# A change to a kernel

A Trainium2 kernel in raw Bass. Each change is traced through the code before it is run; then its result is given, and at the end why.

## The inputs

From the reference program:

~~~python
D_MODEL = 1024
BATCH = 1
SEQ = 256
DEPTH = 2
RET_HEAD_DIM = 128
RET_WIDTH = D_MODEL // 2
RET_HEADS = RET_WIDTH // RET_HEAD_DIM
HGRN_HEAD_DIM = 128
HGRN_WIDTH = D_MODEL - RET_WIDTH
HGRN_HEADS = HGRN_WIDTH // HGRN_HEAD_DIM
MIX_WIDTH = RET_WIDTH + HGRN_WIDTH
IN_WIDTHS = [RET_WIDTH] * 4 + [HGRN_WIDTH] * 5
IN_COLS = sum(IN_WIDTHS)
RET_CHUNK = 128
HGRN_CHUNK = 64
ROPE_BASE = 10000.0
N_EXPERTS = 16
CAPACITY_FACTOR = 2
EXPERT_FF = 1024
NORM_EPS = 1e-6
GRID_W = 64
CTX_LEN = 256
N_MIXERS = 2
N_POOL_GROUPS = 4
POOL_WINDOWS = (2, 4, 8, 16)
POOL_GROUP_DIM = D_MODEL // N_POOL_GROUPS
HEAD_DIM = 128
N_Q_HEADS = D_MODEL // HEAD_DIM
N_KV_HEADS = 2
Q_PER_KV = N_Q_HEADS // N_KV_HEADS
QKV_DIM = (N_Q_HEADS + 2 * N_KV_HEADS) * HEAD_DIM
ROPE_THETA = 10000.0
Q_BLOCK = 128
D_FF = 4 * D_MODEL
N_MOD = 6
EPS = 1e-6
N_POOL_LAYERS = (DEPTH + 1) // 2
N_ATTN_LAYERS = DEPTH // 2
_drawn_inputs = setup_inputs
def setup_inputs(seed=0):
    out = dict(first_inputs(seed))
    for name, value in second_inputs(seed + 1).items():
        if name != "x":
            out[name + "_2"] = value
    return out
def setup_inputs(seed=0):
    import zlib
    import numpy as np
    out = dict(_drawn_inputs(seed))
    spreads = {}
    factors = {'ret_norm_g': 3.622,
     'hgrn_norm_g': 3.33,
     'lower_bounds': 7.72,
     'norm2_g': 2.814,
     'final_norm_g': 2.946,
     'g_mix_pre_2': 3.313,
     'g_mlp_post_2': 2.847,
     'g_q_2': 8.0,
     'g_k_2': 8.0,
     'g_mix_post_2': 5.041,
     'pool_scale_2': 2.768}
    for name, (base, spread) in spreads.items():
        noise = np.random.default_rng([zlib.crc32(name.encode()), seed]).standard_normal(out[name].shape)
        drawn = base * np.exp(spread * noise) if base else spread * noise
        out[name] = __import__('jax').numpy.asarray(drawn.astype(out[name].dtype))
    for name, factor in factors.items():
        out[name] = (out[name] * factor).astype(out[name].dtype)
    return out
~~~

## The kernel

This version passes the check below. Parts that the changes do not touch are left out, as marked.

~~~python
import itertools
from contextlib import ExitStack
import numpy as np
import concourse.bass as bass
from concourse import mybir
ALU = mybir.AluOpType
ACT = mybir.ActivationFunctionType
F32 = mybir.dt.float32
F32R = mybir.dt.float32r
BF16 = mybir.dt.bfloat16
U8 = mybir.dt.uint8
U32 = mybir.dt.uint32
# ... lines 13 to 17 left out
NT = S // P
# ... lines 19 to 27 left out
NQ, NKV = 8, 2
# ... lines 29 to 34 left out
GRID_W = 64
SLOT = 4096
RING1 = 7
RING2 = 4
LATE = RING1 + 2
EARLY = RING1 + 3
LEVELS = (1, 2, 4, 8, 16, 32, 64)
COLS = {}
_n = 0
for _name, _w in (("norm1_g", 16), ("norm2_g", 16), ("ret_g", 8), ("hgrn_g", 8), ("lower", 8),
                  ("b_ada", 96), ("g_mix_pre", 16), ("g_mix_post", 16), ("g_mlp_pre", 16),
                  ("g_mlp_post", 16), ("c", 8), ("c_ctx", 8)):
    COLS[_name] = (_n, _n + _w)
    _n += _w
NCOLS = _n
CONSTS = {}
_n = 0
for _name, _w in (("ident", P), ("cos", NT * P), ("sin", NT * P), ("decay", H4 * 3 * P),
                  ("sel", 2), ("token", NT), ("delta", NEXP)):
    CONSTS[_name] = (_n, _n + _w)
    _n += _w
NCONST = _n
RQ, RK, RV, RG, HQ, HFF, HFB, HI, HG = range(9)
PROJECTIONS = (RQ, RK, HFF, HFB, HQ, RV, HI, RG, HG)
EARLY_AFTER = tuple((kind, t) for kind in (RV, HI, RG, HG) for t in range(2))
# ... lines 60 to 67 stand in the diff
SPREADS = ((0, 0, GROUP, 6), (0, GROUP, NEXP, 7), (1, 0, NEXP, 6))
CTX_UNITS = 8
CTX_MID = ({3: "pool", **{6 + n: n for n in range(8)}},
           {**{3 + n: 8 + n for n in range(8)}, 13: "kv"})
HIDDEN_BANKS = (0, 1, 6, 7)
X_ORDER = (0, 1, 2, 3, 6, 7, 4, 5)
SPLITS = len(PROJECTIONS) + 2
RV_ROWS, HI_ROWS, RG_ROWS, HG_ROWS, OUT_0, OUT_1 = range(SPLITS - 6, SPLITS)
def build_program(nc, x, cols, w_in, w_out, w_router, w_gate, w_up, w_down, final_g, ctx_x, w_ada,
                  w_pool, pool_scale, w_qkv, g_qk, w_o, w_mlp_in, w_mlp_out, consts, masks,
                  bands, rope2, saved, out):
    es = ExitStack()
    at = [640]
    here = {}
    def place(name, shape, dtype=F32, where=None):
        size = int(np.prod(shape[1:])) * (1 if dtype == U8 else 2 if dtype == BF16 else 4)
        offset = at[0] if where is None else here[where]
        here[name] = offset
        if where is None:
            at[0] += (size + 31) // 32 * 32
        return nc.alloc_sbuf_tensor_at(name, list(shape), dtype, offset=offset)
    ring = place("ring", [P, RING1, SLOT])
    ident_all = place("consts_sb", [P, NCONST])
    col = place("cols_sb", [P, NCOLS])
    mods = place("mods", [P, DEPTH, NMOD * KC, 2])
# ... lines 93 to 194 left out
    qst = place("q_stat", [P, 3, NT * NQ])
# ... lines 196 to 221 left out
    qT2 = place("qT2", [P, NQ, S])
# ... lines 223 to 225 left out
    oT = place("oT", [P, NQ, S], where="x_full")
# ... lines 227 to 242 left out
    landed = [S_(f"landed{i}") for i in range(RING1 + 4)]
# ... lines 244 to 253 left out
    items, free_at, count = {}, {}, [0, [0] * (RING1 + 4), [0] * (RING1 + 4)]
    def item(name, slot, dmas):
        count[1][slot] += 16 * dmas
        items[name] = (slot, count[0], count[1][slot])
        free_at[name] = count[2][slot]
        count[0] += 1
        count[2][slot] = count[0]
    rounded_free = []
    for layer in range(DEPTH):
        rounded_free.append(count[2][4:6])
        a, b, c, d = sorted(range(4), key=lambda slot: count[2][slot])
        early = iter(ADA_EARLY[layer])
        for n, kind in enumerate(PROJECTIONS):
            if (kind, 0) in EARLY_AFTER:
                item(("ada", *next(early)), d, 1)
            item(("mix", layer, n), (a, b, c, d, a, b, c, a, b)[n], 1)
            if (kind, 1) in EARLY_AFTER:
                item(("ada", *next(early)), d, 1)
        rounded = [4 + (SPLITS * layer + j) % 2 for j in (OUT_0, OUT_1)]
        own = RING1 - 1
        for n in range(2):
            item(("w_out", layer, n), (c, a)[n], 1)
            count[2][rounded[n]] = count[0]
        for piece, slot in zip(ADA_REST[layer], (b, d)):
            item(("ada", *piece), slot, 1)
        slots = itertools.chain((rounded[0], c, RING1, RING1 + 1, own, EARLY, a, b, d, rounded[1],
                                 LATE),
                                itertools.cycle((c, rounded[0], own, a, b, d, rounded[1])))
        for e in range(NEXP):
            for n in (0, 2):
                for part, slot in enumerate(sorted(itertools.islice(slots, 2))):
                    item(("moe", layer, e, n + part), slot, 2 if (e, n) == (0, 0) else 1)
            for n in (4, 5):
                item(("moe", layer, e, n), next(slots), 1)
            if e in CTX_MID[layer]:
                item(("ctx", CTX_MID[layer][e]), next(slots), 1)
    def block2_first(layer):
        return [("mix2", 0, 0)] if layer == 0 else [("mix2", 1, n) for n in (2, 0, 1, 3, 4)]
    order2 = sorted(range(RING2), key=lambda slot: count[2][slot])
    assert count[2][order2[1]] < count[0] - 1 and count[2][order2[2]] < count[0]
# ... lines 294 to 300 stand in the diff
            item(last_pieces[3], next(ring2), 1)
        for n in range(16):
            item(("mlp", layer, n), next(ring2), 1)
    def wait_landed(pe, name):
        slot, _, value = items[name]
        pe.wait_ge(landed[slot], value)
        return slot_of(slot)
    def slot_of(slot):
        if slot in (LATE, EARLY):
            return (late, early_late)[slot - LATE][:, :]
        return ring[:, slot, :] if slot < RING1 else extra[:, slot - RING1, :]
    def pair_of(low, high):
        assert high < LATE
        return ring[:, low:high + 1:high - low, :] if low < RING1 else extra[:, :, :]
    filled, frees, where_is, read_by = [0] * 8, [0] * 8, {}, {}
    def take(pe, name, bank, readers=1):
        if frees[bank]:
            pe.wait_ge(bank_free[bank], frees[bank])
        frees[bank] += readers
        read_by[name] = (bank_free[bank], frees[bank])
        where_is[name] = (bank, None, None)
        return psum[bank]
    def fill(ins, name):
        bank = where_is[name][0]
        filled[bank] += 1
# ... lines 326 to 334 left out
    def freed(eng, name):
        eng.wait_ge(*read_by[name])
# ... lines 337 to 383 left out
    def _(pe):
# ... lines 385 to 408 left out
        def product(ps, left, right, first, last):
# ... lines 410 to 412 left out
            return mm(ps, ll, rh, start=False, stop=last, skip_group_check=True)
        def ada_item(piece, bank):
            tag = ("ada", *piece)
            w = wait_landed(pe, tag).rearrange("p (c n) -> p c n", c=KC)
            if piece == (0, 0):
                pe.wait_ge(S_("silu_c_ready"), 2)
            ps = take(pe, ("row", *piece), bank)
            for k in range(2):
                for g in range(4):
                    ins = mm(ps[32 * g:32 * g + 32, :], cT[:, 2 * g + k, :], w[:, 2 * g + k, :],
                             start=k == 0, stop=k == 1)
            fill_and_release(ins, ("row", *piece), tag)
# ... lines 425 to 437 left out
        for l in range(DEPTH):
# ... lines 439 to 574 left out
            def early_ada():
# ... lines 576 to 578 left out
                ada_item(ADA_EARLY[l][k], 6)
                early_done[0] += 1
            def rest_ada(k):
                ada_item(ADA_REST[l][k], 2)
            def rest_columns(k):
                ada_columns(("rest", l), ADA_REST[l], k, 3)
            for n, kind in enumerate(PROJECTIONS):
# ... lines 586 to 628 left out
            def logits(t):
                for b in range(2):
                    freed(pe, ("x2", l, t, b))
                name = ("logit", l, t)
                ps = take(pe, name, 4 + t)
                pe.wait_ge(S_("router_landed"), 16 * (l + 1))
                for c in range(KC):
                    ins = mm(ps[:, 0:NEXP], xT[:, c, t * P:(t + 1) * P], wr[:, c, :],
                             start=c == 0, stop=c == KC - 1)
                fill(ins, name)
            amid = {3: lambda: turn_rows(0), 7: lambda: logits(0)}
            first, second = range(KC // 2), range(KC // 2, KC)
            names = [("w_out", l, 0, t) for t in range(NT)]
            out_0 = len(PROJECTIONS)
            rows_times(take(pe, names[0], 0), 0, out_0, 1, chunks=first)
            turn_mixed(1, lambda t: freed(pe, ("hgrn_o", l, t)))
            rows_times(take(pe, names[1], 1), 1, out_0, None, chunks=first)
            fill(rows_times(psum[0], 0, out_0, 1, chunks=second), names[0])
            fill_and_release(rows_times(psum[1], 1, out_0, None, chunks=second), names[1],
                             ("w_out", l, 0))
            for t in range(NT):
                name = ("w_out", l, 1, t)
                ins = rows_times(take(pe, name, t), t, out_0 + 1, None, amid if t else {})
                if t == NT - 1:
                    fill_and_release(ins, name, ("w_out", l, 1))
# ... lines 654 to 670 stand in the diff
                what, first, end, bank = SPREADS[part]
                ps = take(pe, name, bank)
                ins = mm(ps[:, first * CAP:end * CAP], ones[0:NEXP, :],
                         spread[:, what, first:end, :].rearrange("e a b -> e (a b)"),
                         start=True, stop=True)
                fill(ins, name)
            def gather(g, half):
                if (g, half) == (0, 0):
                    for t in range(NT):
                        xs_ready(t)
                    freed(pe, ("spread", l, 0))
                elif (g, half) == (1, 0):
                    freed(pe, ("spread", l, 1))
                name = ("xe", l, g, half)
                ps = take(pe, name, 4 + half)
                for k in range(4):
                    c = 4 * half + k
                    for t in range(NT):
                        ins = mm(ps[:, k * ROWS:(k + 1) * ROWS], xs[:, t, c * P:(c + 1) * P],
                                 onehot[:, t, g * ROWS:(g + 1) * ROWS], start=t == 0,
                                 stop=t == NT - 1)
                fill(ins, name)
            def turn_gates(g, half):
                if (g, half) == (0, 0):
# ... lines 695 to 744 left out
            def down(e):
# ... lines 746 to 748 left out
                if i == 0:
                    banks = [take(pe, name, half) for half, name in enumerate(names)]
# ... lines 751 to 1015 left out
        def last_columns(k, bank, rows_=ada_s):
            ada_columns(("last", k), ADA_LAST[k:k + 1], 0, bank, rows_)
        ada_item(ADA_LAST[0], 2)
# ... lines 1019 to 1033 left out
        last_columns(0, 3)
# ... lines 1035 to 1055 left out
        def project(t, n, name, bank, it, last):
# ... lines 1057 to 1061 left out
            if last:
# ... lines 1063 to 1081 left out
                    ins = turn(ps[:, at_:at_ + P], kv[:, t, 0, g * P:(g + 1) * P], ident)
            fill(ins, "kT")
        ada_item(ADA_LAST[1], 1)
        turn_tile(0)
        last_columns(1, 1)
        pe.wait_ge(S_("out_added"), out_done[1] + 8)
        post_rows("rows_mix1", 4)
        for t in range(NT):
            for b in range(2):
                freed(pe, ("xa", t, b))
            project(t, 2, ("kv", t), 6 + t, ("mix2", 1, 2), t == NT - 1)
            project(t, 0, ("q", 0, t), 2 + t, ("mix2", 1, 0), t == NT - 1)
            if t == 0:
                turn_tile(1)
            else:
                turn_keys()
            project(t, 1, ("q", 1, t), 4 + t, ("mix2", 1, 1), t == NT - 1)
        def turn_queries(pair, bank):
            pe.wait_ge(S_("q_rot_ready"), 3 + pair // 2)
            name = ("qT", pair)
            ps = take(pe, name, bank)
            for head in (2 * pair, 2 * pair + 1):
                for t in range(NT):
                    at_ = (head % 2) * S + t * P
                    ins = turn(ps[:, at_:at_ + P], qr[:, t, head * P:(head + 1) * P], ident)
# ... lines 1107 to 1112 stand in the diff
        def scores(u):
            head, t = divmod(u, NT)
            name = ("s", u)
            ps = take(pe, name, (0, 1, 6, 7)[u % 4])
            ins = mm(ps[:, :], qT2[:, head, t * P:(t + 1) * P], kT2[:, head // 4, :],
                     start=True, stop=True)
            fill(ins, name)
        def turn_probs(u):
            name = ("pT", u)
            pe.wait_ge(S_("prob_ready"), u + 1)
            ps = take(pe, name, 2 + u % 2)
            for j in range(4):
                ins = turn(ps[:, j * P:(j + 1) * P], pr[:, u % 2, j * P:(j + 1) * P], ident)
            fill(ins, name)
        def values(head):
            name = ("o", head)
            freed(pe, ("pT", 2 * head))
            freed(pe, ("pT", 2 * head + 1))
            ps = take(pe, name, 4 + head % 2)
            g = head // 4
            for j in range(4):
                left = (kv[:, j, 1, g * P:(g + 1) * P] if j < NT
                        else cv[:, j - NT, g * P:(g + 1) * P])
                ins = mm(ps[:, 0:S], left, prT[:, j, :], start=j == 0, stop=j == 3)
            fill(ins, name)
        scores(0)
        scores(1)
        for u in range(NQ * NT):
            if u == 1:
                for pair in (2, 3):
                    turn_queries(pair, 2 + pair)
            if u + 2 == NQ:
                for pair in (2, 3):
# ... lines 1146 to 1154 stand in the diff
        for t in range(NT):
            for n in range(2):
                it = ("mix2", 1, 3 + n)
                w = wait_landed(pe, it).rearrange("p (c n) -> p c n", c=KC)
                name = ("wo", n, t)
                ps = take(pe, name, 6 - 2 * t + n, readers=2)
                for c in range(KC):
                    if c >= NQ - 2:
                        freed(pe, ("o", c))
                    ins = mm(ps[:, :], oT[:, c, t * P:(t + 1) * P], w[:, c, :], start=c == 0,
                             stop=c == KC - 1)
                if t == NT - 1:
                    fill_and_release(ins, name, it)
                else:
                    fill(ins, name)
            if t == 0:
                post_rows("rows_mlp1", 2)
        ada_item(ADA_LAST[2], 0)
        ada_item(ADA_LAST[3], 1)
        last_columns(2, 2)
        transposes("xm1", lambda t: xs2[:, t, :], xs2_ready, first=4)
        last_columns(3, 3, ada_t)
        mlp(1)
    @block.scalar
    def _(act):
# ... lines 1180 to 1234 left out
        def exp_and_silu():
            expect("lower_shifted")
            f(lb[:, 2, :, :], lb[:, 2, :, :], ACT.Exp).then_inc(S_("lower_exp"), 1)
            for i, name in enumerate(("c", "c_ctx")):
                f(cT[:, :, i], C(name), ACT.Silu).then_inc(S_("silu_c_ready"), 1)
        def ada_row(piece, rows_=ada_s):
            name = ("row", *piece)
            ps = full(act, name)
            free(f(rows_[:, :], ps[:, :], ACT.Copy), name)
# ... lines 1244 to 1251 left out
        for l in range(DEPTH):
# ... lines 1253 to 1270 left out
            for d, kind in enumerate((HFF, HFB)):
# ... lines 1272 to 1311 left out
            for kind in PROJECTIONS:
                if kind in where:
                    for t in range(NT):
# ... lines 1315 to 1329 left out
                        if (kind, t) in EARLY_AFTER:
                            ada_row(next(early))
# ... lines 1332 to 1340 left out
                return C("ret_g", H4 * l + c) if c < H4 else C("hgrn_g", H4 * l + c - H4)
            high_chunks(("mix", l), mix_gain, (0, 1))
            for t in range(NT):
                name = ("hgrn_o", l, t)
                ps = full(act, name)
                step(f(kdec[:, t, 0:2, :].rearrange("p a n -> p (a n)"), ps[:, :],
                       ACT.Square, accum_out=ssq[:, t:t + 1]))
                f(std[:, t:t + 1], ssq[:, t:t + 1], ACT.Sqrt, bias=eps[:, :],
                  scale=1.0 / W4).then_inc(S_("std_ready"), 1)
            high_item(l, OUT_1)
            high_chunks(("mix", l), mix_gain, (2, 3))
            def out_ready(t):
                for n in range(2):
                    freed(act, ("w_out", l, n, t))
            def odd_rows(t):
                name = ("x2", l, t, 1)
                ps = full(act, name)
                for c in range(4):
                    ins = f(xT[:, 4 + c, t * P:(t + 1) * P], ps[:, c * P:(c + 1) * P], ACT.Identity,
                            scale=C("norm2_g", KC * l + 4 + c))
                    if c < 3:
                        step(ins)
                free(ins, name)
            for t in range(NT):
                norm_stats(1, lambda _, t=t: out_ready(t), lambda _, t=t: h[:, t, :],
# ... lines 1366 to 1379 stand in the diff
                           accum_out=ssq[:, 2 + t:3 + t]))
                f(std[:, 2:4], ssq[:, 2:4], ACT.Sqrt, bias=eps[:, :],
                  scale=1.0 / D).then_inc(S_("std_ready"), 1)
            def ctx_odd(tag, l2, which):
                odd_chunks(tag, lambda c: cxT[:, c, :],
                           lambda c: mod_gain[:, l2, which, 1, c:c + 1],
                           lambda c: mods[:, l2, 3 * which * KC + c, 1:2])
            def ctx_row(i):
                for half in range(2):
                    name = ("crow", i, half)
                    ps = full(act, name)
                    free(f(crow[:, half * 512:(half + 1) * 512], ps[:, :], ACT.Copy), name)
            def ctx_step(e):
                if (l, e) == (0, 2):
                    act.wait_ge(S_("ctx_landed"), 16)
                    ctx_stats(cx)
                elif (l, e) == (0, 3):
                    odd_chunks("cpool_d", lambda c: cdiffT[:, c, :],
                               lambda c: mod_gain[:, 0, 0, 1, c:c + 1])
                    for half in range(2):
                        name = ("cscale", half)
                        ps = full(act, name)
                        free(f(crow[:, half * 512:(half + 1) * 512], ps[:, :], ACT.Copy), name)
                elif (l, e) == (0, 4):
                    for t in range(NT):
# ... lines 1405 to 1492 left out
        def bank_stats(t, names):
            for half, name in enumerate(names):
# ... lines 1495 to 1524 left out
        def mlp(l):
# ... lines 1526 to 1535 left out
            def blocks(i, last):
                for n in range(4):
                    plan = hidden_plan if n < 2 else output_plan
                    for unit in range(4):
                        if not (last and n == 3):
# ... lines 1541 to 1560 left out
        ada_row(ADA_LAST[0])
# ... lines 1562 to 1574 left out
        ada_row(ADA_LAST[1])
# ... lines 1576 to 1578 left out
        for t in range(NT):
            name = ("kv", t)
            ps = full(act, name)
            step(f(kv[:, t, :, :], ps[:, :].rearrange("p (a b) -> p a b", a=2), ACT.Copy))
            free(f(xs2[:, t, 0:2 * P], ps[:, 0:2 * P], ACT.Square), name)
            expect("k_sum2_ready")
            heads = slice(t * NKV, (t + 1) * NKV)
            f(kst[:, 1, heads], kst[:, 0, heads], ACT.Sqrt, bias=eps[:, :],
              scale=1.0 / P).then_inc(S_("k_std_ready"), 1)
            for n in range(2):
                name = ("q", n, t)
                ps = full(act, name)
                part = slice(n * 512, (n + 1) * 512)
                f(q_sq[:, t, part], ps[:, :], ACT.Square).then_inc(S_("q_sq_ready"), 1)
                free(f(q_raw[:, t, part], ps[:, :], ACT.Copy), name)
                expect("q_sum_ready")
                heads = slice(t * NQ + 4 * n, t * NQ + 4 * n + 4)
                f(qst[:, 1, heads], qst[:, 0, heads], ACT.Sqrt, bias=eps[:, :],
                  scale=1.0 / P).then_inc(S_("q_std_ready"), 1)
                if (n, t) == (0, 0):
                    odd_modulated(1)
        def query_copies(pair):
            name = ("qT", pair)
            ps = full(act, name)
            free(f(qT2[:, 2 * pair:2 * pair + 2, :], ps[:, :].rearrange("p (a t) -> p a t", a=2),
# ... lines 1604 to 1609 stand in the diff
            ps = full(act, name)
            free(f(pr[:, u % 2, :], ps[:, :], ACT.Exp, bias=soft[:, u % 4, 1:2],
                   scale=HEAD_SCALE, accum_out=soft[:, u % 4, 2:3]), name)
        exponentials(0)
        for u in range(NQ * NT):
            if u + 1 < NQ * NT:
                exponentials(u + 1)
            if u == 1:
                for pair in (2, 3):
                    query_copies(pair)
            name = ("pT", u)
            ps = full(act, name)
# ... lines 1622 to 1627 stand in the diff
            if t:
                ada_row(ADA_LAST[2])
            pre_norm(t, 1)
            if t == 0:
                row_of("rows_mlp1", 0, 1)
        ada_row(ADA_LAST[3], ada_t)
        high_modulated("xm1", 1, lambda b: freed(act, ("last", 2 + b // 2)))
        mlp(1)
        for t in range(NT):
            post_norm(t, 1)
    @block.vector
    def _(dve):
        turn = InTurn(dve, "dve_step")
        tick, step, free = turn.tick, turn.tick, turn.free
        v = nc.vector
        tt, ts, stt = turn(v.tensor_tensor), turn(v.tensor_scalar), turn(v.scalar_tensor_tensor)
        copy, reciprocal, reduce = turn(v.tensor_copy), turn(v.reciprocal), turn(v.tensor_reduce)
        memset, top8, top8_at = turn(v.memset), turn(v.max), turn(v.max_index)
        replace, copy_where = turn(v.match_replace), turn(v.copy_predicated)
        seen = {}
        def expect(name, k=1):
            seen[name] = seen.get(name, 0) + k
            dve.wait_ge(S_(name), seen[name])
        def normalise(tiles, src, out, signal, first=0):
# ... lines 1652 to 1673 left out
        def split_chunks(tag, gain, after=lambda b: None, banks=range(4)):
# ... lines 1675 to 1686 left out
        def ada_bias(tag, batch):
            ps = full(dve, tag)
            runs = []
            for k, (layer, n) in enumerate(batch):
                if runs and runs[-1][0] == layer and runs[-1][1] + runs[-1][3] == n:
                    runs[-1][3] += 1
                else:
                    runs.append([layer, n, k, 1])
            for layer, n, k, some in runs:
                ins = tt(mods[:, layer, 4 * n:4 * (n + some), :],
                         ps[:, 8 * k:8 * (k + some)].rearrange("p (a b) -> p a b", b=2),
                         C("b_ada", NMOD * KC * layer + 4 * n, 4 * some).unsqueeze(2)
                         .broadcast_to([P, 4 * some, 2]), ALU.add)
                if k + some < len(batch):
                    tick(ins)
            free(ins, tag)
        def gains(layer, which, pre):
            at_ = (3 * which + 1) * KC
            for s in range(2):
                tick(stt(mod_gain[:, layer, which, s, :], mods[:, layer, at_:at_ + KC, s], 1.0,
                         C(pre, KC * layer, KC), ALU.add, ALU.mult))
# ... lines 1708 to 1729 left out
        for l in range(DEPTH):
# ... lines 1731 to 1748 left out
            for i, kind in enumerate((RQ, RK)):
# ... lines 1750 to 1823 left out
            for kind in PROJECTIONS[5:]:
# ... lines 1825 to 1829 left out
                if kind == HG:
# ... lines 1831 to 1846 left out
                    ada_bias(("early", l), ADA_EARLY[l])
# ... lines 1848 to 1935 left out
                name = ("xe", l, g, half)
                ps = full(dve, name)
                part = slice(4 * half, 4 * half + 4)
                free(tt(xeT[:, g % 2, part, :], ps[:, :].rearrange("p (c s) -> p c s", c=4),
                        gain2[:, part, :], ALU.mult), name)
            for half in range(2):
                gathered(0, half)
            def gates_of():
                freed(dve, ("spread", l, 1))
                name = ("spread", l, 2)
                ps = full(dve, name)
                for t in range(NT):
                    marks = onehot[:, t, :].rearrange("p (g i s) -> p g i s", g=NGROUP, i=GROUP)
                    gates = ps[:, :].rearrange("p (g i s) -> p g i s", g=NGROUP, i=GROUP)
                    tick(tt(gated[:, t, :, 0:GROUP, :], marks, gates, ALU.mult))
                    ins = tt(gated[:, t, :, GROUP:, :], marks[:, :, 0:GROUP - 1, :],
                             gates[:, :, 0:GROUP - 1, :], ALU.mult)
                    if t == 0:
                        tick(ins)
                free(ins, name)
            def add_sums(g, t):
                for half in range(2):
                    name = ("sum", l, g, t, half)
                    ps = full(dve, name)
# ... lines 1960 to 1967 stand in the diff
                          first=2)
            def ctx_even(tag, l2, which):
                even_chunks(tag, lambda c: cxT[:, c, :],
                            lambda c: mod_gain[:, l2, which, 1, c:c + 1],
                            lambda c: mods[:, l2, 3 * which * KC + c, 1:2])
            def ctx_add(i):
                freed(dve, ("crow", i, 0))
                freed(dve, ("crow", i, 1))
                expect("std_ready")
                step(reciprocal(rinv[:, 2:4], std[:, 2:4]))
                for t in range(NT):
                    tick(stt(cy[:, t, :], cy[:, t, :], rinv[:, 2 + t:3 + t], crow[:, :],
                             ALU.mult, ALU.mult))
                    tt(cx[:, t, :], cx[:, t, :], cy[:, t, :],
                       ALU.add).then_inc(S_("ctx_x_ready"), 1)
            def ctx_step(e):
                if (l, e) in ((0, 2), (0, 5), (1, 2), (1, 12)):
                    ctx_normalise()
                elif (l, e) == (0, 3):
                    even_chunks("cpool_d", lambda c: cdiffT[:, c, :],
                                lambda c: mod_gain[:, 0, 0, 1, c:c + 1])
                elif (l, e) in ((0, 6), (1, 3)):
                    ctx_even(("cxm", l), 0, 1)
                elif (l, e) == (1, 13):
# ... lines 1992 to 2084 left out
        def last_bias(k):
            ada_bias(("last", k), ADA_LAST[k:k + 1])
# ... lines 2087 to 2091 left out
        def gate_banks(t, names, tag):
            for half, name in enumerate(names):
# ... lines 2094 to 2131 left out
        def mlp(l, tag):
# ... lines 2133 to 2163 left out
            def blocks(i, last):
                for n in range(4):
                    plan = hidden_plan if n < 2 else output_plan
                    for unit in range(4 if n < 2 else tiles):
                        if not (last and n == 3):
# ... lines 2169 to 2171 left out
                        elif not (last and n == 3):
# ... lines 2173 to 2190 left out
        last_bias(0)
# ... lines 2192 to 2209 left out
        last_bias(1)
# ... lines 2211 to 2248 left out
        def q_rows(t, n):
            expect("q_sq_ready")
            heads = slice(t * NQ + 4 * n, t * NQ + 4 * n + 4)
# ... lines 2252 to 2259 left out
            step(tt(rows_, rows_, qst[:, 2, heads].unsqueeze(2).broadcast_to([P, 4, P]),
                    ALU.mult))
            tmp = ((q_tmp2[:, 0, :], q_tmp2[:, 1, :]) if (t, n) == (NT - 1, 1)
                   else (q_tmp[:, 0, 0:512], q_tmp[:, 1, 0:512]))
            rotate(q_, t, 4, 0, tmp, qr[:, t, part]).then_inc(S_("q_rot_ready"), 1)
        k_rows(0)
        even_modulated(1)
        q_rows(0, 0)
        q_rows(0, 1)
        k_rows(1)
        q_rows(1, 0)
        ps = full(dve, "kT")
        free(copy(kT2[:, :, 0:S], ps[:, :].rearrange("p (g s) -> p g s", g=NKV)), "kT")
        q_rows(1, 1)
        def score_max(u):
            name = ("s", u)
            ps = full(dve, name)
            step(reduce(soft[:, u % 4, 0:1], ps[:, :], AX.X, ALU.max))
            ts(soft[:, u % 4, 1:2], soft[:, u % 4, 0:1], -HEAD_SCALE, None,
               ALU.mult).then_inc(S_("score_max_ready"), 1)
        def take_values(head):
            name = ("o", head)
            ps = full(dve, name)
            free(copy(oT[:, head, :], ps[:, 0:S]), name)
# ... lines 2284 to 2289 stand in the diff
            ts(pr[:, u % 2, :], pr[:, u % 2, :], soft[:, u % 4, 3:4], None,
               ALU.mult).then_inc(S_("prob_ready"), 1)
            if u + 2 < NQ * NT:
# ... lines 2293 to 2298 stand in the diff
            gate_banks(t, [("wo", n, t) for n in range(2)], "rows_mix1")
            add_scaled(t, ys[:, t, :])
            if t:
                last_bias(2)
            normalise_x4(t, 1)
        split_modulated("xm1", 1, lambda: last_bias(3))
        dve.wait_ge(S_("ys_cleared"), 2)
        mlp(1, "rows_mlp1")
        gate_sum(1, "rows_mlp1")
        add_scaled(1, gated_sum)
    @block.gpsimd
    def _(pool):
        g = nc.gpsimd
        turn = InTurn(pool, "pool_step")
        g.memset(ones[:, :], 1.0)
        g.memset(eps[:, :], EPS)
        g.memset(cT[:, :, :], 0.0).then_inc(S_("ones_ready"), 1)
        for l in range(DEPTH):
            if l == 0:
                full(pool, ("cpool_d", 3))
            else:
                pool.wait_ge(S_("ctx_landed"), 32)
            freed(pool, ("early", l))
            at_ = (3 * l + 2) * KC
# ... lines 2323 to 2338 left out
            turn.tick()
            tt(dg[:, :, :], ident.unsqueeze(1).broadcast_to([P, KC, P]),
               gate_col[:, :].unsqueeze(2).broadcast_to([P, KC, P]),
               ALU.mult).then_inc(S_("diag_ready"), 1)
        def split_odd_banks(tag):
            for b in (1, 3):
                freed(pool, (tag, b))
                part = slice(2 * b, 2 * b + 2)
                ins = tt(x_low[:, part, :], x_full[:, part, :], x_high[:, part, :].bitcast(F32),
                         ALU.subtract)
                ins.then_inc(S_("x_split_by_pool"), 1)
        def clear_sums(tiles, added):
            pool.wait_ge(S_("x4_ready"), added)
            turn(g.memset)(ys[:, 0:tiles, :], 0.0).then_inc(S_("ys_cleared"), 1)
        for half in range(2):
            freed(pool, ("pool_scale", half))
        slot, _, value = items[("mix2", 0, 0)]
        pool.wait_ge(landed[slot], value)
        pool.wait_ge(S_("xs2_ready"), NT)
        w = ring[:, slot, 0:2048].rearrange("p (g k e) -> p g k e", g=4, k=2)
        scale = rows[:, 2, :].rearrange("p (g e) -> p g e", g=4)
        for half in range(2):
            some = w[:, 2 * half:2 * half + 2, :, :]
            tt(some, some, scale[:, 2 * half:2 * half + 2, :].unsqueeze(2)
               .broadcast_to([P, 2, 2, 256]), ALU.mult).then_inc(S_("pool_w_ready"), 1)
# ... lines 2364 to 2373 stand in the diff
    @block.sync
    def _(sp):
        sp.dma_start(h[:, :, :], x.rearrange("(t p) d -> p t d", p=P)).then_inc(
            S_("x_landed"), 16)
        def load(name, sources, view):
            slot = items[name][0]
            if free_at[name]:
                sp.wait_ge(weights_used, free_at[name])
            for out_, src in zip(view(slot_of(slot)), sources):
                sp.dma_start(out_, src).then_inc(landed[slot], 16)
        def chunked(w):
            return [w.rearrange("(c p) n -> p c n", p=P)]
        def eight(slot_):
            return [slot_.rearrange("p (c n) -> p c n", c=KC)]
        def four(slot_):
            return [slot_.rearrange("p (c n) -> p c n", c=4)]
        for l in range(DEPTH):
            def early(name):
                what, owner, n = name
                if what == "mix":
                    kind = PROJECTIONS[n]
                    src = w_in[l, :, kind * 512:(kind + 1) * 512]
                else:
                    src = (w_ada if what == "ada" else w_out)[owner, :, n * 512:(n + 1) * 512]
                if name == ("mix", l, 0):
# ... lines 2399 to 2422 left out
            FIRST_OWN = next(n for n in range(6) if items[("moe", l, 0, n)][0] == RING1 - 1)
# ... lines 2424 to 2429 left out
            for name in sorted(names, key=turn_of):
# ... lines 2431 to 2434 left out
                if (l, name[0]) == (1, "moe"):
# ... lines 2436 to 2438 left out
                    for part, what in enumerate((cx, cy)):
# ... lines 2440 to 2469 left out
            for e in range(NEXP):
                for n in (2, 3, 0, 1, 4, 5) if e == 0 else range(6):
# ... lines 2472 to 2474 left out
                    if (e, n) == (2, 1):
                        ctx_rows_and_bands()
                    if (e, n) not in ((0, FIRST_OWN), (0, 5), (1, 3), (1, 4)):
                        load_expert(e, n)
                    if (e, n) == (0, 3):
                        freed(sp, ("hgrn_o", l, NT - 1))
                        sp.dma_start(wr[:, :, :], w_router[l].rearrange("(p c) e -> p c e", c=KC)
                                     ).then_inc(S_("router_landed"), 16)
                        load_expert(0, 5)
                        for piece in ADA_REST[l]:
                            early(("ada", *piece))
                    if (e, n) == (0, 1):
                        load_expert(1, 3)
                if e in CTX_MID[l]:
                    load_ctx(CTX_MID[l][e])
        for l in range(DEPTH):
            def block2_load(name):
                n = name[2]
                if name == ("mix2", 0, 0):
                    load(name, [w_pool.rearrange("g (k p) e -> p (g k) e", p=P)],
                         lambda s_: [s_[:, 0:2048].rearrange("p (c e) -> p c e", c=8)])
                elif name[0] == "ada":
                    load(name, chunked(w_ada[1, :, n * 512:(n + 1) * 512]), eight)
                elif n < 3:
# ... lines 2499 to 2505 stand in the diff
                block2_load(last_pieces[0])
                sp.dma_start(band[:, :, :, :].rearrange("p a b c -> p (a b c)"),
                             bands).then_inc(S_("bands_landed"), 16)
                block2_load(("mix2", 0, 0))
                names = []
            for name in sorted(names, key=lambda name: (free_at[name], items[name][1])):
                block2_load(name)
            def mlp_load(n, src_in, src_out):
                slot = items[("mlp", l, n)][0]
                whole, src = ((eight, src_in) if n < 2 else (four, src_out))
                sp.dma_start(whole(ring[:, slot, :])[0],
                             src.rearrange("(c p) n -> p c n", p=P)).then_inc(landed[slot], 16)
            for n in range(4):
                sp.wait_ge(weights_used, free_at[("mlp", l, n)])
                mlp_load(n, w_mlp_in[l, :, n % 2 * 512:(n % 2 + 1) * 512],
                         w_mlp_out[l, n % 2 * 512:(n % 2 + 1) * 512, :])
# ... lines 2522 to 2527 stand in the diff
                    sp.wait_ge(weights_used, 4 * i + (number + 1))
                    at_ = bass.ds(i * 1024 + (1024 + n % 2 * 512), 512)
                    mlp_load(n, w_mlp_in[l, :, at_], w_mlp_out[l, at_, :])
        for t in range(NT):
            sp.wait_ge(S_("x4_ready"), X4_TOTAL - NT + t + 1)
            sp.dma_start(out[t * P:(t + 1) * P, :], x4[:, t, :]).then_inc(S_("stored"), 16)
        sp.wait_ge(S_("stored"), 16 * NT)
    es.close()
X4_BEFORE = {"mlp0": 2 + 2, "mlp1": 2 + 2 + 2 + 2}
X4_TOTAL = 2 + 2 + 2 + 2 + 2
def shape_constants():
    f = np.float32
    tok = np.arange(S)
    half = P // 2
    inv = f(10000.0) ** (-np.arange(half, dtype=f) / f(half))
    ang = tok.astype(f)[:, None] * inv[None, :]
    cos = np.concatenate([np.cos(ang)] * 2, 1)
    sin = np.concatenate([-np.sin(ang), np.sin(ang)], 1)
    def by_tile(a):
        return a.reshape(NT, P, -1).transpose(1, 0, 2).reshape(P, -1)
    gamma = np.log1p(-(2.0 ** (-5.0 - np.arange(H4, dtype=f)))).astype(f)
    dist = np.abs(np.arange(3 * P)[None, :] - P - np.arange(P)[:, None]).astype(f)
    decay = np.exp(gamma[None, :, None] * dist[:, None, :]) * HEAD_SCALE
    sel = np.zeros((P, 2), f)
# ... lines 2552 to 2565 left out
    for g, w in enumerate(WINDOWS):
# ... lines 2567 to 2612 left out
~~~

## The check

Each version is built for the chip and then run in the instruction-level simulator with its race detector on. The run must end, and the outputs must be finite and agree with the reference within bounds. A version can fail by a data race, a semaphore race, a deadlock, NaN or inf, wrong values, a read of memory that it has not written, or a refusal by the build. The simulator fills memory that was never written with NaN and refuses most reads of bytes that still belong to an earlier tile.

## Change 1, to the kernel above

~~~diff
--- before.py
+++ after.py
@@ -60,8 +60,8 @@
 def pieces(layer, first, end):
     return [(layer, n) for n in range(first, end)]
 ADA_EARLY = (pieces(0, 0, 8), pieces(0, 10, 12) + pieces(1, 0, 6))
-ADA_REST = (pieces(0, 8, 10), pieces(1, 10, 12))
-ADA_LAST = pieces(1, 8, 10) + pieces(1, 6, 8)
+ADA_REST = (pieces(0, 8, 10), [])
+ADA_LAST = pieces(1, 8, 10) + pieces(1, 6, 8) + pieces(1, 10, 12)
 GROUP = 4
 NGROUP = NEXP // GROUP
 ROWS = GROUP * CAP
@@ -294,7 +294,10 @@
     ring2, last_pieces = itertools.cycle(order2), [("ada", *piece) for piece in ADA_LAST]
     for layer in range(DEPTH):
         item(last_pieces[layer], RING1 - 1 if layer else next(ring2), 1)
-        for name in block2_first(layer):
+        for k, name in enumerate(block2_first(layer)):
+            if k == 3:
+                item(last_pieces[4], RING1 - 1, 1)
+                item(last_pieces[5], RING1 - 1, 1)
             item(name, next(ring2), 1)
         if layer:
             item(last_pieces[2], RING1 - 1, 1)
@@ -654,17 +657,20 @@
                 else:
                     fill(ins, name)
             turn_rows(1)
-            rest_ada(0)
+            if ADA_REST[l]:
+                rest_ada(0)
             logits(1)
-            rest_columns(0)
+            if ADA_REST[l]:
+                rest_columns(0)
             pe.wait_ge(S_("affinity_ready"), NT * (l + 1))
             name = ("affT", l)
             ps = take(pe, name, 5)
             for t in range(NT):
                 ins = turn(ps[0:NEXP, t * P:(t + 1) * P], aff[:, t, :], ident)
             fill(ins, name)
-            rest_ada(1)
-            rest_columns(1)
+            if ADA_REST[l]:
+                rest_ada(1)
+                rest_columns(1)
             def spread_out(part):
                 pe.wait_ge(S_("spread_ready"), 3 * l + part + 1)
                 name = ("spread", l, part)
@@ -1107,6 +1113,7 @@
             fill(ins, name)
         for pair in range(2):
             turn_queries(pair, 2 + pair)
+        ada_item(ADA_LAST[4], 6)
         for pair in range(2):
             freed(pe, ("qT", pair))
         freed(pe, "kT")
@@ -1146,9 +1153,14 @@
                     freed(pe, ("qT", pair))
             if u + 2 < NQ * NT:
                 scores(u + 2)
+            if u == 0:
+                last_columns(4, 7)
             if u and u % 2 == 0:
                 values(u // 2 - 1)
             turn_probs(u)
+            if u == NQ * NT - 2:
+                ada_item(ADA_LAST[5], 0)
+        last_columns(5, 1)
         values(NQ - 1)
         freed(pe, ("o", NQ - 4))
         freed(pe, ("o", NQ - 3))
@@ -1366,14 +1378,16 @@
                            lambda _, t=t: xs[:, t, :], first=t)
                 odd_rows(t)
             step(f(spare[:, :], eps[:, :], ACT.Exp))
-            ada_row(ADA_REST[l][0])
+            if ADA_REST[l]:
+                ada_row(ADA_REST[l][0])
             for t in range(NT):
                 expect("router_max_ready")
                 name = ("logit", l, t)
                 ps = full(act, name)
                 free(f(logit[:, t, :], ps[:, 0:NEXP], ACT.Exp, scale=rinv[:, t:t + 1],
                        bias=rstats[:, t, 1:2], accum_out=rstats[:, t, 2:3]), name)
-            ada_row(ADA_REST[l][1])
+            if ADA_REST[l]:
+                ada_row(ADA_REST[l][1])
             def ctx_stats(src):
                 for t in range(NT):
                     step(f(cxn[:, t, :], src[:, t, :], ACT.Square,
@@ -1604,6 +1618,7 @@
                    ACT.Copy), name)
         for pair in range(2):
             query_copies(pair)
+        ada_row(ADA_LAST[4])
         def exponentials(u):
             expect("score_max_ready")
             name = ("s", u)
@@ -1622,6 +1637,8 @@
             t = u % NT
             free(f(prT[:, :, t * P:(t + 1) * P], ps[:, :].rearrange("p (a t) -> p a t", a=4),
                    ACT.Copy), name)
+            if u == NQ * NT - 2:
+                ada_row(ADA_LAST[5])
         first_high(1)
         for t in range(NT):
             bank_stats(t, [("wo", n, t) for n in range(2)])
@@ -1960,8 +1977,8 @@
                     part = slice(half * 512, (half + 1) * 512)
                     free(tt(h[:, t, part], h[:, t, part], ps[:, :], ALU.add), name)
             gains(l, 0, "g_mix_pre")
-            ada_bias(("rest", l), ADA_REST[l])
             if l == 0:
+                ada_bias(("rest", l), ADA_REST[l])
                 gains(0, 1, "g_mlp_pre")
             def ctx_normalise():
                 normalise(NT, lambda t: cx[:, t, :], lambda t: cxn[:, t, :], "ctx_rows_ready",
@@ -2284,6 +2301,7 @@
         score_max(0)
         score_max(1)
         gains(1, 1, "g_mlp_pre")
+        last_bias(4)
         for u in range(NQ * NT):
             freed(dve, ("s", u))
             step(reciprocal(soft[:, u % 4, 3:4], soft[:, u % 4, 2:3]))
@@ -2293,6 +2311,7 @@
                 score_max(u + 2)
             if u >= 2 and u % 2 == 0:
                 take_values(u // 2 - 1)
+        last_bias(5)
         take_values(NQ - 1)
         first_low(1)
         for t in range(NT):
@@ -2364,10 +2383,11 @@
         diagonal(0, 1, 0, "g_mlp_post")
         split_odd_banks("xm0")
         clear_sums(NT, X4_BEFORE["mlp0"])
-        freed(pool, ("rest", 1))
         full(pool, ("rows_mlp0", 0, 1))
         diagonal(1, 0, 0, "g_mix_post")
         full(pool, ("rows_mix1", 0, 1))
+        freed(pool, ("last", 4))
+        freed(pool, ("last", 5))
         diagonal(1, 1, 0, "g_mlp_post")
         split_odd_banks("xm1")
         clear_sums(NT, X4_BEFORE["mlp1"])
@@ -2499,7 +2519,7 @@
                     load(name, chunked(w_qkv[:, n * 512:(n + 1) * 512]), eight)
                 else:
                     load(name, chunked(w_o[:, (n - 3) * 512:(n - 2) * 512]), eight)
-            names = block2_first(l) + (last_pieces[1:] if l else last_pieces[:1])
+            names = block2_first(l) + (last_pieces[1:2] + last_pieces[3:] if l else last_pieces[:1])
             if l == 0:
                 sp.wait_ge(S_("ctx_x_ready"), 2 * NT)
                 full(sp, (("cxa", 1), 3))
@@ -2522,6 +2542,8 @@
             if l == 0:
                 sp.dma_start(rope_c[:, :, :, :].rearrange("p a b c -> p (a b c)"),
                              rope2).then_inc(S_("rope2_landed"), 16)
+            else:
+                block2_load(last_pieces[2])
             with sp.Fori(0, 3) as i:
                 for n in range(4):
                     number = items[("mlp", l, n)][1]
~~~

### Trace

1. Hunks in order.
- `ADA_REST[1]` becomes empty. `ADA_LAST` grows to six pieces: 0..1 = (1,8),(1,9); 2..3 = (1,6),(1,7); 4..5 = (1,10),(1,11).
- Item list, layer 1: pieces 4 and 5 go to slot RING1-1 = 6, before the fourth mix2 name.
- PE: `rest_ada` and `rest_columns` are guarded.
- PE: `ada_item(ADA_LAST[4], 6)` comes after the first query turns.
- PE: `last_columns(4, 7)` at u = 0, `ada_item(ADA_LAST[5], 0)` at u = 14, `last_columns(5, 1)` after the loop.
- Scalar: the rest rows are guarded; rows for 4 and 5 are added, writing `ada_s`.
- Vector: `ada_bias(("rest", l), ...)` only for l = 0; `last_bias(4)` and `last_bias(5)` are added.
- Pool: the wait on ("rest", 1) goes; waits on ("last", 4) and ("last", 5) come before `diagonal(1, 1, 0, ...)`.
- Sync: piece 2 leaves `names` and is loaded after the first four mlp loads of layer 1.

2. Do the item numbers match PE consumption? `block2_first(1)` gives n = 2, 0, 1, 3, 4, so k = 3 is n = 3. With B the number of piece 1, the numbers are: piece 1 = B, mix2 2/0/1 = B+1..B+3, piece 4 = B+4, piece 5 = B+5, mix2 3/4 = B+6, B+7, piece 2 = B+8, piece 3 = B+9, mlp 0..3 = B+10..B+13. PE consumes piece 1, the three projections, piece 4, piece 5 at u = 14, then `("mix2", 1, 3 + n)` released at t = 1, then pieces 2 and 3, then mlp. The orders agree.

3. Slot 6: pieces 1, 4, 5, 2 in turn. free_at is B+1 for piece 4, B+5 for piece 5, B+6 for piece 2. The `landed[6]` targets rise by 16 in that item order, and the sync loads run 1, 4, 5, 2 when sorted by free_at with piece 2 later. Each load waits for release of the one before, so two DMAs never share the semaphore in flight. No ambiguity there.

4. Bank use of piece 4. Its row takes bank 6, last used by kv t = 0, which scalar frees. Scalar calls `ada_row(ADA_LAST[4])` after `query_copies(0)` and `(1)`, before `exponentials(0)`. PE scores(0) and scores(1) use banks 0 and 1; scores(2) takes bank 6 and `take` waits for that row's free. Columns 4 then take bank 7, before scores(3) takes it at u = 1. Vector runs score_max(0), score_max(1), gains, then `last_bias(4)`; columns 4 need nothing later from vector, since `turn_probs(0)` follows them on PE. The chain closes without a cycle.

5. Piece 5. At u = 14 bank 0 was last held by scores(12), freed by scalar's exponentials(12). PE issues the row after `turn_probs(14)`, and scalar reads it after copying pT 14. Columns 5 take bank 1, last held by scores(13). Vector reaches `last_bias(5)` after its u = 15 trip, and `turn_probs(15)` precedes columns 5 on PE. `ada_s` is rewritten by row 5 only after its fill, which PE issues behind columns 4; the body of `ada_columns` is left out, but it is PE work behind which row 5 queues, and matmuls complete in program order by the Trainium skill's TensorE page. That holds.

6. Empty rest in layer 1. `zip(ADA_REST[1], (b, d))` creates no items, and the sync loop `for piece in ADA_REST[l]` loads none. The PE, scalar and vector uses are guarded together. The pool wait on ("rest", 1), which would have had no writer, is removed. Gate columns (1,10),(1,11) are read by `diagonal(1, 1, 0, ...)` behind both new `freed` waits. Balanced. The lines of `turn_of` are left out and no finding rests on them.

7. Now the moved load of piece 2. Who must run before it? Sync for l = 1: `for n in range(4): sp.wait_ge(weights_used, free_at[("mlp", l, n)])`, each followed by `mlp_load`, and only then `else: block2_load(last_pieces[2])`. The question is what those four waits demand.

8. `ring2` cycles over four slots. In layer 1 its consecutive draws are: mix2 2 → r0, 0 → r1, 1 → r2, 3 → r3, 4 → r0, piece 3 → r1, mlp 0 → r2, mlp 1 → r3, mlp 2 → r0, mlp 3 → r1. The new pieces 4 and 5 use slot 6 and draw nothing. Whatever the starting phase, mlp 3 comes four draws after piece 3 and shares its slot.
- free_at mlp 0 = B+4 (after mix2 1).
- free_at mlp 1 = B+7 (after mix2 3).
- free_at mlp 2 = B+8 (after mix2 4).
- free_at mlp 3 = B+10 (after piece 3).

9. Can `weights_used` reach B+10 before piece 2 is loaded? The count advances by one per released item: the Fori wait `4 * i + (number + 1)` shows that unit. B+10 includes piece 2 (number B+8) and piece 3 (B+9). PE program order is `ada_item(ADA_LAST[2], 0)` then `ada_item(ADA_LAST[3], 1)`. The first does `wait_landed(pe, tag)` on `landed[6]`, whose last increment comes from the piece 2 load. That load stands on sync behind `wait_ge(weights_used, B+10)`. At best the count stops at B+8 with PE waiting on `landed[6]`, while sync waits for B+10.

10. Could another queue issue the load, or could sync skip the wait? `names` is now `last_pieces[1:2] + last_pieces[3:]`, that is pieces 1, 3, 4, 5, so no earlier load of piece 2 exists. Piece 3 itself lands early (its slot is free after mix2 0 at B+3), but PE cannot reach it. The cycle is PE → `landed[6]` → sync → `weights_used` → PE, with no timing in it.

11. Weighing. The bank, row buffer and slot-6 changes in steps 3 to 6 close on waits in the printed lines. The one fault found is the position of the piece 2 load: it sits behind the fourth mlp load, whose slot is freed only by piece 3, consumed after piece 2. It is certain on every schedule and arises before any output is stored. The forecast is a run that stops with PE and sync waiting on each other.

Verdict before the run: it deadlocks (chance of passing: 3 in 100).

### Result

The version deadlocked.

~~~text
DeadlockException: Deadlock detected!
simulate(): machine quiescent with 5 timeline(s) still parked — deadlock:
  Core 0: PE waits for SP, SP waits for PE.
  The program has branches, so an instruction said to be still to come may never run.
  Core 0: PE is stuck at I-6888 (EventSemaphore, just before kernel.py:425): landed6 (Sem106) is 528 and must be >= 544. SP I-12510 (DMACopy, kernel.py:2403) would add 16, but comes 1 instruction after I-12508, where SP is stuck.
  Core 0: SP is stuck at I-12508 (DMACopy, kernel.py:2536): weights_used (Sem111) is 276 and must be >= 278. PE I-6896 (Matmult, kernel.py:425) would add 1, but comes 8 instructions after I-6888, where PE is stuck; 5 more instructions would add to it.
  Core 0: DVE is stuck at I-11488 (EventSemaphore, just before kernel.py:357): bank_full2 (Sem114) is 23 and must be >= 24. PE I-6912 (Matmult, kernel.py:435) would add 1, but comes 22 instructions after I-6888, where PE is stuck.
  Core 0: ACT is stuck at I-8899 (EventSemaphore, just before kernel.py:357): weights_used (Sem111) is 276 and must be >= 277. PE I-6896 (Matmult, kernel.py:425) would add 1, but comes 8 instructions after I-6888, where PE is stuck; 5 more instructions would add to it.
  Core 0: PL is stuck at I-11890 (EventSemaphore, just before kernel.py:357): bank_free5 (Sem125) is 75 and must be >= 76. ACT I-8916 (Activation, kernel.py:357) would add 1, but comes 10 instructions after I-8899, where ACT is stuck.
~~~

## Trying a fix

Steps 7 to 10 found this. PE needs `landed6` at 544 but has 528; SP, at 276, waits for `weights_used` 278, B+10 of step 8, ahead of `block2_load(last_pieces[2])`. ACT waits for 277, the release of piece 2. That load must precede the fourth `mlp_load`; its own B+6 belongs between mlp 0 and mlp 1.

~~~diff
--- before.py
+++ after.py
@@ -2537,4 +2537,6 @@
                              src.rearrange("(c p) n -> p c n", p=P)).then_inc(landed[slot], 16)
             for n in range(4):
+                if (l, n) == (1, 1):
+                    block2_load(last_pieces[2])
                 sp.wait_ge(weights_used, free_at[("mlp", l, n)])
                 mlp_load(n, w_mlp_in[l, :, n % 2 * 512:(n % 2 + 1) * 512],
@@ -2543,6 +2545,4 @@
                 sp.dma_start(rope_c[:, :, :, :].rearrange("p a b c -> p (a b c)"),
                              rope2).then_inc(S_("rope2_landed"), 16)
-            else:
-                block2_load(last_pieces[2])
             with sp.Fori(0, 3) as i:
                 for n in range(4):
~~~

The sync waits now rise: B+4 for mlp 0, B+6 for piece 2, B+7, B+8 and B+10 for the rest. B+6 needs only piece 5, whose load stands earlier in `names`, so PE can reach it. Piece 2 is still loaded once, and no target or item number changes. The remaining risk is a fault in the last columns, modulation or second mlp that the deadlock hid; the printed waits there close, so it weighs little. Chance of passing: 91 in 100.

The patched version passed the check.

The pass confirms that piece 2 can load once piece 5 is released, and that the rest of the second mlp closes in the simulator; the patched version was not run on a chip. The patch cures the fault and gives up no part of the change: the waits behind the moved load ask for B+7 or more. By the code, a place just before the wait of mlp 2 or mlp 3, or the end of `names`, would also close it.

## Why change 1 failed

The deciding rule comes from the code: a queue stopped at a wait issues nothing behind it, so each wait ahead of a load has to be reachable without that load. Before the change, `names` took all of `last_pieces[1:]` in layer 1, so piece 2 was loaded ahead of the mlp waits. A chip would hang too, because the cycle is between semaphore waits and has no timing in it (not run).

The trace in hindsight. The forecast was right and for the right cause. Step 8 decided it with `free_at mlp 3 = B+10`, and step 9 closed the cycle with the order of pieces 2 and 3 on PE. Step 5 leaned on the left-out body of `ada_columns`, and step 6 left `turn_of` aside. The failing run reached the wait for piece 2, so the items before it, pieces 4 and 5 among them, had been released. The pass of the patched version supports the bank, row buffer and slot 6 findings of steps 3 to 6, in the simulator only.

To carry over. When a load is moved later on an in-order issuing queue, compute the release count that each wait now ahead of it demands, and check that the consumer can reach that count without consuming the moved load.
